# A change to a kernel

A Trainium2 kernel in raw Bass. Each change is traced through the code before it is run; then its result is given, and at the end why.

## The inputs

From the reference program:

~~~python
D_MODEL = 1024
BATCH = 1
SEQ = 256
DEPTH = 2
N_MIXERS = 2
N_MEM = 256
HEAD_DIM = 64
MIX_WIDTH = D_MODEL
MEM_HEADS = 4
MEM_WIDTH = MEM_HEADS * HEAD_DIM
TOK_WIDTH = MIX_WIDTH - MEM_WIDTH
DIFF_HEADS = TOK_WIDTH // (2 * HEAD_DIM)
DIFF_V_DIM = 2 * HEAD_DIM
DIFF_WIDTH = DIFF_HEADS * DIFF_V_DIM
QK_A = DIFF_HEADS * 2 * HEAD_DIM
WIN_Q_HEADS = TOK_WIDTH // HEAD_DIM
WIN_GROUP = 3
WIN_KV_HEADS = WIN_Q_HEADS // WIN_GROUP
WIN_Q_WIDTH = WIN_Q_HEADS * HEAD_DIM
WIN_KV_WIDTH = WIN_KV_HEADS * HEAD_DIM
WIN_WIDTH = WIN_Q_WIDTH
WINDOW = 128
BLOCK = 128
D_FF = 2816
A_IN = 2 * QK_A + DIFF_WIDTH + MEM_WIDTH
B_IN = WIN_Q_WIDTH + 2 * WIN_KV_WIDTH + MEM_WIDTH
N_A = (DEPTH + 1) // 2
N_B = DEPTH // 2
DN_ALPHA = (2 * DEPTH) ** 0.25
DN_BETA = (8 * DEPTH) ** -0.25
LN_EPS = 1e-5
NEG = -1e30
kernel_name = 'hybrid_diffattn_swa_gqa_memory_macaron_deepnorm'
~~~

The reference program's inputs, by name, type and shape:

~~~text
x: float32 [1, 256, 1024]
mem: float32 [1, 256, 1024]
ffn1_w13: float32 [2, 1024, 5632]
ffn1_w2: float32 [2, 2816, 1024]
ln1_g: float32 [2, 1024]
ln1_b: float32 [2, 1024]
w_mem_kv: float32 [2, 1024, 512]
w_out: float32 [2, 1024, 1024]
ln2_g: float32 [2, 1024]
ln2_b: float32 [2, 1024]
ffn2_w13: float32 [2, 1024, 5632]
ffn2_w2: float32 [2, 2816, 1024]
ln3_g: float32 [2, 1024]
ln3_b: float32 [2, 1024]
a_w_in: float32 [1, 1024, 2560]
a_lambda_q1: float32 [1, 64]
a_lambda_k1: float32 [1, 64]
a_lambda_q2: float32 [1, 64]
a_lambda_k2: float32 [1, 64]
a_subln_g: float32 [1, 128]
b_w_in: float32 [1, 1024, 1536]
b_sink: float32 [1, 12]
~~~

## The kernel

This version passes the check below. Parts that the changes do not touch are left out, as marked.

~~~python
import math
from contextlib import ExitStack
import concourse.bass as bass
from concourse import mybir
F32 = mybir.dt.float32
F32R = mybir.dt.float32r
ALU = mybir.AluOpType
ACT = mybir.ActivationFunctionType
AX_X = mybir.AxisListType.X
P = 128
RING = 3
UNIT = 2048
HEAD = 64
# ... lines 14 to 16 left out
WIN_HEADS = 12
# ... lines 18 to 21 left out
LAM_INIT = 0.8 - 0.6 * math.exp(-0.3 * 0)
# ... lines 23 to 35 left out
def plan_mixer(kind):
# ... lines 37 to 47 left out
    pieces = [("proj", name, half) for name in order for half in range(2)]
    pieces += [("out", n, t) for n in OUT_ORDER[:2] for t in range(2)]
    last_proj = 2 * len(order) - 1
    steps = []
    to_score, to_turn, to_multiply, to_cat = [], [], [], list(OUT_ORDER)
    finished, done, to_lo, exped = {}, {}, [], []
    for i, piece in enumerate(pieces + [("end",)]):
# ... lines 55 to 60 stand in the diff
            to_cat = [n for n in to_cat if n not in ready]
        while to_multiply and finished.get(values_of(to_multiply[0][0]), i) < i and to_multiply[0][2] < i:
            g, c, _ = to_multiply.pop(0)
            steps.append(("values", g, c))
            done[g] = i
        steps += [("probs", g) for g in exped]
# ... lines 67 to 72 left out
        while to_turn and to_turn[0][1] + scores_to_turn <= i and len(to_multiply) + len(halves(to_turn[0][0])) <= 2:
            g, _ = to_turn.pop(0)
# ... lines 75 to 99 left out
def build(nc, x_in, mem_in, w13_in, w2_in, ln_g, ln_b, w_mem_kv, w_out, a_w_in, lambdas, subln_g,
          b_w_in, b_sink, out):
    depth, dm, ff2 = w13_in[0].shape
    ff = ff2 // 2
    seq = x_in.shape[1]
    KT = dm // P
    TT = seq // P
# ... lines 107 to 112 left out
    for layer in range(depth):
        for half in range(2):
            ffn_first_unit[layer, half] = len(units)
            units += [(kind, layer, half, n) for kind, n in plan_ffn()]
            if half == 0:
                for step in mixers[layer]:
                    for name in unit_names(step):
                        mixer_unit[layer, name] = len(units)
                        units.append(("proj" if step[0] == "proj" else "out", layer, name, 0))
    dmas_of = lambda unit: {"w13": 2, "w2": 1, "out": 1}.get(
        unit[0], 4 if unit[1] == 1 and unit[2] in ("q0", "q1", "q2") else
# ... lines 124 to 130 stand in the diff
                 or unit[0] == "out" and unit[2] == OUT_ORDER[3]]
    proj_of, n_proj = {}, 0
    ffn_first_proj, projections, cat_needs = {}, [], {}
    job_of, n_jobs = {}, 0
    def new_job(key):
# ... lines 136 to 144 stand in the diff
    act_copies, dve_copies = {}, {}
    for layer in range(depth):
        for half in range(2):
# ... lines 148 to 158 stand in the diff
                        proj_of[layer, step[1]] = n_proj
                        n_proj += 1
                        projections.append(("mixer", (layer, step[1])))
                        if step[1] == "mem_v" or step[1][0] == "v":
# ... lines 163 to 165 left out
                    elif step[0] == "scores":
                        scores_count[layer, step[1]] = n_scores
                        n_scores += 1
                    elif step[0] == "turn":
                        new_job((layer, *step[1:]))
                        values_count[layer, step[1], step[2]] = n_values
                        n_values += 1
                        if kinds[layer] == "A" and step[1] >= 2:
# ... lines 174 to 189 stand in the diff
            return ctx.enter_context(nc.sbuf_tensor(name, shape, dt))
        def sem(name):
            return ctx.enter_context(nc.semaphore(name))
        raw = [sb(f"raw{i}", [P, UNIT]) for i in range(RING)]
        w_hi = [sb(f"w_hi{i}", [P, UNIT], F32R) for i in range(RING)]
        w_lo = [sb(f"w_lo{i}", [P, UNIT], F32R) for i in range(RING)]
        x = sb("x", [P, TT, dm])
        x_t_hi = sb("x_t_hi", [P, KT, seq], F32R)
        x_t_lo = sb("x_t_lo", [P, KT, seq], F32R)
        mem_t_hi = sb("mem_t_hi", [P, KT, seq], F32R)
        mem_t_lo = sb("mem_t_lo", [P, KT, seq], F32R)
        act_hi = sb("act_hi", [P, KT, seq], F32R)
        act_lo = sb("act_lo", [P, KT, seq], F32R)
        wide = sb("wide", [P, TT, dm])
# ... lines 204 to 209 left out
        q_mem = sb("q_mem", [P, 2, seq])
# ... lines 211 to 214 left out
        ident = sb("ident", [P, P])
# ... lines 216 to 230 left out
        sink = sb("sink", [P, WIN_HEADS])
        minus_sink = sb("minus_sink", [P, WIN_HEADS])
        sub_gain = sb("sub_gain", [P, P])
        lam_in = sb("lam_in", [P, 4, HEAD])
        lam_prod = sb("lam_prod", [P, 2, HEAD])
        lam_dot = sb("lam_dot", [P, 2])
        lam_exp = sb("lam_exp", [P, 2])
        minus_lam = sb("minus_lam", [P, 1])
        Y = ctx.enter_context(nc.psum_tensor("Y", [P, TT, dm], F32))
        G = ctx.enter_context(nc.psum_tensor("G", [P, 2, 2, seq], F32))
        T = ctx.enter_context(nc.psum_tensor("T", [P, 2, 512], F32))
        raw_landed = [sem(f"raw_landed{i}") for i in range(RING)]
        hi_made = sem("hi_made")
        lo_made = sem("lo_made")
        unit_used = sem("unit_used")
        silu_made = sem("silu_made")
        gate_steps = sem("gate_steps")
        y_full = sem("y_full")
        turn_full = sem("turn_full")
        turn_copied = sem("turn_copied")
        turn_free = [sem(f"turn_free{i}") for i in range(2)]
        scores_full = sem("scores_full")
        scores_free = sem("scores_free")
        max_made = sem("max_made")
        exp_made = sem("exp_made")
        probs_made = sem("probs_made")
# ... lines 257 to 265 stand in the diff
        var_made = sem("var_made")
# ... lines 267 to 273 stand in the diff
        dist_made = sem("dist_made")
        lam_dotted = sem("lam_dotted")
        lam_exped = sem("lam_exped")
        dve_done = sem("dve_done")
        pool_done = sem("pool_done")
        out_landed = sem("out_landed")
        block = ctx.enter_context(nc.Block())
# ... lines 281 to 288 stand in the diff
                kind, layer, which, n = units[u]
                dst = raw[u % RING]
                done = raw_landed[u % RING]
                if u >= RING:
                    sp.wait_ge(lo_made, at(u - RING + 1, FFN_UNIT_STEP, turn))
                if kind == "w13":
                    src = w13_in[which][layer].rearrange("(k p) n -> p k n", p=P)
# ... lines 296 to 302 stand in the diff
                    src = w.rearrange("(m p) n -> p m n", p=P)
                    to = dst[:, :].rearrange("p (m n) -> p m n", m=2)
                    sp.dma_start(to, src[:, bass.ds(at(2 * pair, 4, turn), 2), :]).then_inc(done, 16)
                else:
                    name = which
                    if name in ("mem_k", "mem_v"):
                        w, cols = w_mem_kv[layer], [(4 * HEAD if name == "mem_v" else 0, 4 * HEAD)]
                    elif layer == 0:
# ... lines 311 to 318 left out
                    else:
# ... lines 320 to 325 left out
                        elif name == "v":
# ... lines 327 to 330 left out
                    src = w.rearrange("(k p) n -> p k n", p=P)
                    to = dst[:, :].rearrange("p (k n) -> p k n", k=KT)
                    at_col = 0
# ... lines 334 to 339 stand in the diff
                    for j in range(FFN_HEAD):
                        load(u0 + j)
                    with sp.Fori(0, FFN_TURNS) as turn:
# ... lines 343 to 346 left out
                    if half == 0:
# ... lines 348 to 350 left out
            norm = 3 * depth - 1
            for t in range(TT):
                for h in range(2):
                    sp.wait_ge(x_made, 4 * norm + 2 * t + h + 1)
                    sp.dma_start(out[0, t * P:(t + 1) * P, h * 512:(h + 1) * 512],
                                 x[:, t, h * 512:(h + 1) * 512]).then_inc(out_landed, 16)
            sp.wait_ge(out_landed, 16 * 2 * TT)
        @block.gpsimd
        def _(pool):
            count = [0]
            def link(ins):
                count[0] += 1
                ins.then_inc(pool_done, 1)
                pool.wait_ge(pool_done, count[0])
# ... lines 365 to 370 left out
            def norm_rstd(norm):
                for t in range(TT):
                    pool.wait_ge(var_made, TT * norm + t + 1)
# ... lines 374 to 388 left out
        def _(act):
            def load_gain(norm):
                i, layer = norm % 3, norm // 3
                buf = norm % 2
                for j, src in enumerate((ln_g[i], ln_b[i])):
                    act.dma_start(gain[buf][:, j, :], src[layer:layer + 1, :].to_broadcast([P, dm]))\
                       .then_inc(gain_landed[buf], 16)
            def split_hi(u, turn=None):
                if u >= n_units:
                    return
                per = 16 * 2 * dmas_of(units[u])
                act.wait_ge(raw_landed[u % RING], at(landed_at[u], per, turn))
# ... lines 401 to 412 stand in the diff
                def after(j, turn=None):
                    kind, n = plan[j]
                    if kind == "w13":
                        p = p0 + n
                        act.wait_ge(unit_used, at(u0 + j + 1, FFN_UNIT_STEP, turn))
                        act.activation(silu[:, p % 2, :], G[:, p % 2, 0, :], ACT.Silu).then_inc(silu_made, 1)
# ... lines 419 to 428 stand in the diff
                for j in range(FFN_HEAD + 6 * FFN_TURNS, 31):
# ... lines 430 to 447 stand in the diff
                    act.wait_ge(lam_dotted, 1)
                    act.activation(lam_exp[:, :], lam_dot[:, :], ACT.Exp).then_inc(lam_exped, 1)
                for step in mixers[layer]:
                    if step[0] == "proj" and step[2] == 1:
                        name = step[1]
                        u, p = mixer_unit[layer, name], proj_of[layer, name]
                        if (layer, name) in act_copies:
# ... lines 455 to 463 left out
                            elif kinds[layer] == "B":
# ... lines 465 to 467 left out
                                last = act.activation(q_k[:, j % 2, :, :], bank, ACT.Copy, scale=scale)
                            else:
                                h = int(name[2])
                                if h >= 2:
                                    act.wait_ge(scores_full, scores_count[layer, 2 + h - 2] + 1)
# ... lines 473 to 478 stand in the diff
                        g = step[1]
                        n = scores_count[layer, g]
# ... lines 481 to 492 left out
                    elif step[0] == "turn":
                        job = job_of[layer, step[1], step[2]]
                        n = values_count[layer, step[1], step[2]]
                        copy_turned(job, probs_t[:, n % 2].rearrange("p a b -> p (a b)"))
                    elif step[0] == "values":
                        if (layer, step[1]) in rms_count:
                            n = rms_count[layer, step[1]]
                            job = job_of[layer, step[1], step[2]]
# ... lines 501 to 503 left out
                            for t in range(TT):
                                act.activation(squares[:, n % 2, t, :], T[:, job % 2, t * P:(t + 1) * P], ACT.Square,
# ... lines 506 to 521 stand in the diff
            for i, v in enumerate(lambdas):
                act.dma_start(lam_in[:, i, :], v[0:1, :].to_broadcast([P, HEAD])).then_inc(small_landed, 16)
            act.dma_start(sub_gain[:, :], subln_g[0:1, :].to_broadcast([P, P])).then_inc(small_landed, 16)
            act.dma_start(sink[:, :], b_sink[0:1, :].to_broadcast([P, WIN_HEADS])).then_inc(small_landed, 16)
            load_gain(0)
            load_gain(1)
            for layer in range(depth):
# ... lines 529 to 535 left out
        def _(dve):
            count = [0]
            def link(ins):
                count[0] += 1
                ins.then_inc(dve_done, 1)
                dve.wait_ge(dve_done, count[0])
            def split_lo(u, turn=None):
                if u >= n_units:
                    return
# ... lines 545 to 560 stand in the diff
                plan = plan_ffn()
                def after(j, turn=None):
                    kind, n = plan[j]
                    if kind == "w13":
                        b, slot, c = (p0 + n) % 2, n % 4, chunk0 + n
                        dve.wait_ge(silu_made, at(c + 1, 4, turn))
                        dve.tensor_tensor(gated[:, b, :], silu[:, b, :], G[:, b, 1, :], ALU.mult)\
                           .then_inc(gate_steps, 1)
                        dve.wait_ge(gate_steps, at(3 * c + 1, 12, turn))
                        dve.tensor_copy(act_hi[:, slot, :], gated[:, b, :]).then_inc(gate_steps, 1)
                        dve.wait_ge(gate_steps, at(3 * c + 2, 12, turn))
                        dve.tensor_tensor(act_lo[:, slot, :], gated[:, b, :], act_hi[:, slot, :].bitcast(F32),
                                          ALU.subtract).then_inc(gate_steps, 1)
# ... lines 574 to 583 stand in the diff
                for j in range(FFN_HEAD + 6 * FFN_TURNS, 31):
                    after(j)
            def norm(n):
# ... lines 587 to 589 left out
                for t in range(TT):
                    halves = [slice(h * 512, (h + 1) * 512) for h in range(2)]
                    for h, part in enumerate(halves):
                        if (t, h) == (TT - 1, 1):
                            dve.wait_ge(unit_used, last_unit[n] + 1)
                        else:
                            dve.wait_ge(y_full, (2 * TT - 1) * n + 2 * t + h + 1)
                        dve.scalar_tensor_tensor(out=wide[:, t, part], in0=Y[:, t, part], scalar=c, in1=x[:, t, part],
                                                 op0=ALU.mult, op1=ALU.add).then_inc(y_read, 1)
                        dve.wait_ge(y_read, 2 * (TT * n + t) + h + 1)
# ... lines 600 to 602 left out
                    dve.tensor_scalar(var_eps[:, t:t + 1], mean_var[:, t, 1:2], LN_EPS / alpha ** 2, None,
                                      ALU.add).then_inc(var_made, 1)
                    for h, part in enumerate(halves):
                        link(dve.scalar_tensor_tensor(out=wide[:, t, part], in0=wide[:, t, part],
                                                      scalar=mean_var[:, t, 0:1], in1=g[:, 0, part],
                                                      op0=ALU.subtract, op1=ALU.mult))
                        if h == 0:
# ... lines 610 to 624 stand in the diff
                    dve.wait_ge(small_landed, 16 * 6)
                    for i in range(2):
                        last = dve.tensor_tensor(lam_prod[:, i, :], lam_in[:, 2 * i, :], lam_in[:, 2 * i + 1, :], ALU.mult)
                    link(last)
                    dve.tensor_reduce(lam_dot[:, :], lam_prod[:, :, :], AX_X, ALU.add).then_inc(lam_dotted, 1)
                    dve.tensor_scalar(minus_sink[:, :], sink[:, :], -1.0, None, ALU.mult)
                    link(dve.tensor_scalar(sub_gain[:, :], sub_gain[:, :], 1.0 - LAM_INIT, None, ALU.mult))
                    dve.wait_ge(lam_exped, 1)
                    link(dve.tensor_tensor(minus_lam[:, :], lam_exp[:, 1:2], lam_exp[:, 0:1], ALU.subtract))
                    link(dve.tensor_scalar(minus_lam[:, :], minus_lam[:, :], -LAM_INIT, None, ALU.add))
                for step in mixers[layer]:
                    if step[0] == "proj" and step[2] == 1:
                        name = step[1]
                        u, p = mixer_unit[layer, name], proj_of[layer, name]
                        if (layer, name) in dve_copies:
                            dve.wait_ge(unit_used, u + 1)
                            if name == "mem_v":
                                dst = v_mem[:, :, :]
                            elif a:
                                dst = v_tok[:, :, 256 * int(name[1]):256 * int(name[1]) + 256]
                            else:
                                dst = v_tok[:, :, 0:256]
                            dve.tensor_copy(dst, G[:, p % 2, :, :]).then_inc(dve_copied, 1)
                    elif step[0] == "lo":
                        split_lo(mixer_unit[layer, step[1]] + RING)
                    elif step[0] == "scores":
# ... lines 651 to 654 left out
                        if n >= PROBS:
                            g_before = [s for s, m in scores_count.items() if m == n - PROBS][0]
                            dve.wait_ge(turn_full, last_job_of(*g_before) + 1)
# ... lines 658 to 702 left out
                    elif step[0] == "values":
                        g, c = step[1:]
                        job, n = job_of[layer, g, c], values_count[layer, g, c]
                        b = scores_count[layer, g] % PROBS
                        bank = T[:, job % 2, :]
                        if (layer, g) in rms_count:
                            r = rms_count[layer, g]
                            dve.wait_ge(rms_made, r + 1)
                            col = (g - 2) * P
# ... lines 712 to 715 left out
                        else:
                            dve.wait_ge(values_full, n + 1)
                            head = WIN_HEADS + 2 * g + c if g < 2 else window_heads(g - 2)[c]
                            for t in range(TT):
                                last = dve.tensor_scalar(
                                    wide[:, t, head * HEAD:(head + 1) * HEAD], bank[:, t * HEAD:(t + 1) * HEAD],
                                    inv[:, b, c, t:t + 1], None, ALU.mult)
# ... lines 723 to 733 stand in the diff
            flat = lambda s: s[:, :, :].rearrange("p a b -> p (a b)")
            link(dve.scalar_tensor_tensor(out=flat(minus_dist), in0=flat(minus_dist), scalar=-1.0,
                                          in1=flat(minus_dist), op0=ALU.mult, op1=ALU.min))
# ... lines 737 to 746 stand in the diff
                norm(3 * layer)
                mixer(layer)
                norm(3 * layer + 1)
                ffn(layer, 1)
                norm(3 * layer + 2)
        @block.tensor
        def _(pe):
            PASSES = [(0, 0), (0, 1), (1, 0)]
            def job_done(job):
                pe.wait_ge(turn_free[job % 2], job // 2 + 1)
# ... lines 757 to 770 stand in the diff
                moving = (src_hi, src_lo)
                view = [w[u % RING][:, :].rearrange("p (k g n) -> p k g n", k=KT, g=2) for w in (w_hi, w_lo)]
                for g in parts:
                    for k in range(KT):
                        if norm is not None and g == 0 and k % 4 == 0:
                            x_turned(norm, k // 4)
                        for i, (wi, xi) in enumerate(PASSES):
                            last = pe.matmul(G[:, p % 2, g, :], view[wi][:, k, g, :], moving[xi][:, k, :],
                                             start=(k == 0 and i == 0), stop=(k == KT - 1 and i == 2))
                if 1 in parts:
                    last.then_inc(unit_used, 1)
# ... lines 782 to 792 left out
            def accumulate(u, slots, t, first, stop=False):
                view = [w[u % RING][:, :].rearrange("p (m n) -> p m n", m=2) for w in (w_hi, w_lo)]
                stationary = (act_hi, act_lo)
                for half in range(2):
# ... lines 797 to 802 left out
                    if stop and (t, half) != (TT - 1, 1):
                        last.then_inc(y_full, 1)
                return last
            def bank_free(p, turn=None):
                if p < 2:
                    return
# ... lines 809 to 847 stand in the diff
                j = FFN_HEAD + 6 * FFN_TURNS
                unit(j)
                unit(j + 1)
                wait_weights(u0 + j + 2)
                pe.wait_ge(gate_steps, 3 * (chunk0 + FF_CHUNKS - 2))
                for t in range(TT):
                    last = accumulate(u0 + j + 2, [(FF_CHUNKS - 4) % 4, (FF_CHUNKS - 3) % 4], t, False)
                    if t == TT - 1:
                        last.then_inc(unit_used, 1)
                    if t == 0:
                        wait_weights(u0 + j + 3)
                        pe.wait_ge(gate_steps, 3 * (chunk0 + FF_CHUNKS))
# ... lines 860 to 872 stand in the diff
                for step in mixers[layer]:
                    if step[0] == "proj":
# ... lines 875 to 882 stand in the diff
                            feature_major(u, p, mem_t_hi, mem_t_lo, (half,))
                        elif name == "mem_v":
                            token_major(u, p, mem_t_hi, mem_t_lo, (half,))
                        elif name[0] == "v":
# ... lines 887 to 898 stand in the diff
                            pe.wait_ge(act_copied, act_copies[layer, f"qk{g - 2}"])
                            q, k = q_k[:, g % 2, 0, :], q_k[:, g % 2, 1, :]
# ... lines 901 to 912 left out
                    elif step[0] == "turn":
                        g, c = step[1:]
                        job = job_of[layer, g, c]
# ... lines 916 to 923 left out
                        last.then_inc(turn_full, 1)
                    elif step[0] == "values":
                        g, c = step[1:]
                        job, n = job_of[layer, g, c], values_count[layer, g, c]
                        pe.wait_ge(turn_copied, job + 1)
                        if g < 2:
                            pe.wait_ge(dve_copied, dve_copies[layer, "mem_v"])
# ... lines 931 to 939 left out
                        for t in range(TT):
                            for kt in range(TT):
                                last = pe.matmul(T[:, job % 2, t * width:(t + 1) * width],
                                                 probs_t[:, n % 2, kt, t * P:(t + 1) * P], v[:, kt, :],
                                                 start=(kt == 0), stop=(kt == TT - 1))
# ... lines 945 to 951 stand in the diff
                        for m in range(2):
                            for t in range(TT):
# ... lines 954 to 967 stand in the diff
                        last = accumulate(u, [2 * kp, 2 * kp + 1], t, first)
                        if t == 1:
                            last.then_inc(unit_used, 1)
                    elif step[0] == "outs":
                        for t in range(TT):
                            for kp in step[1:]:
# ... lines 974 to 996 stand in the diff
_INS = ["x", "mem", "ffn1_w13", "ffn1_w2", "ln1_g", "ln1_b", "w_mem_kv", "w_out", "ln2_g", "ln2_b",
# ... lines 998 to 1016 left out
~~~

## The check

Each version is built for the chip and then run in the instruction-level simulator with its race detector on. The run must end, and the outputs must be finite and agree with the reference within bounds. A version can fail by a data race, a semaphore race, a deadlock, NaN or inf, wrong values, a read of memory that it has not written, or a refusal by the build. The simulator fills memory that was never written with NaN and refuses most reads of bytes that still belong to an earlier tile.

## Change 1, to the kernel above

~~~diff
--- before.py
+++ after.py
@@ -55,6 +55,10 @@
         last = piece[0] == "end"
         if not last:
             steps.append(piece)
+        if piece == ("proj", "mem_k", 1):
+            steps.append(("turn_x", 0))
+        if piece == ("proj", "mem_v", 0):
+            steps.append(("turn_x", 1))
         if i >= last_proj:
             ready = [n for n in to_cat if all(done.get(g, i) < i for g in head_groups(kind, n))][:2]
             steps += [("cat", n) for n in ready]
@@ -124,7 +128,7 @@
         2 if unit[1] == 0 and str(unit[2]).startswith("qk") else 1)
     landed_at, total = [], [0] * RING
     for n, unit in enumerate(units):
-        total[n % RING] += 16 * dmas_of(unit)
+        total[n % RING] += 16 * (dmas_of(unit) - (n == 0))
         landed_at.append(total[n % RING])
     n_units = len(units)
     last_unit = [n for n, unit in enumerate(units) if unit[0] == "w2" and unit[3] == FF_CHUNKS // 2 - 1
@@ -136,9 +140,15 @@
         nonlocal n_jobs
         job_of[key] = n_jobs
         n_jobs += 1
-    for key in [("x", -1, t, h) for t in range(TT) for h in range(2)] + [("mem", t, h) for t in range(TT) for h in range(2)]:
-        new_job(key)
-    cat_of = {}
+    g_turn_of = {}
+    def new_g_turn(key):
+        nonlocal n_proj
+        g_turn_of[key] = (n_proj, len(g_turn_of))
+        projections.append(("turning", len(g_turn_of) - 1))
+        n_proj += 1
+    for t in range(TT):
+        for h in range(2):
+            new_job(("mem", t, h))
     values_count, n_values = {}, 0
     rms_count, n_rms = {}, 0
     scores_count, n_scores = {}, 0
@@ -148,11 +158,6 @@
             ffn_first_proj[layer, half] = n_proj
             n_proj += FF_CHUNKS
             projections += [("chunk", FF_CHUNKS * (2 * layer + half) + f) for f in range(FF_CHUNKS)]
-            norm = 3 * layer + 2 * half
-            if norm < 3 * depth - 1:
-                for t in range(TT):
-                    for h in range(2):
-                        new_job(("x", norm, t, h))
             if half == 0:
                 for step in mixers[layer]:
                     if step[0] == "proj" and step[2] == 0:
@@ -174,16 +179,11 @@
                             rms_count[layer, step[1]] = n_rms
                             n_rms += 1
                     elif step[0] == "cat":
-                        cat_of[layer, step[1]] = (n_proj, len(cat_of))
-                        projections.append(("cat", len(cat_of) - 1))
-                        n_proj += 1
+                        new_g_turn(("cat", layer, step[1]))
                         heads_jobs = [j for key, j in job_of.items() if len(key) == 3 and key[0] == layer
                                       and key[1] in head_groups(kinds[layer], step[1])]
                         cat_needs[layer, step[1]] = [max(j for j in heads_jobs if j % 2 == b)
                                                      for b in range(2) if any(j % 2 == b for j in heads_jobs)]
-                for t in range(TT):
-                    for h in range(2):
-                        new_job(("x", 3 * layer + 1, t, h))
     ctx = ExitStack()
     with ctx:
         def sb(name, shape, dt=F32):
@@ -257,9 +257,9 @@
         values_full = sem("values_full")
         squares_made = sem("squares_made")
         rms_made = sem("rms_made")
-        cat_full = sem("cat_full")
-        cat_hi_made = sem("cat_hi_made")
-        cat_made = sem("cat_made")
+        g_turn_full = sem("g_turn_full")
+        g_turn_hi = sem("g_turn_hi")
+        g_turn_lo = sem("g_turn_lo")
         act_copied = sem("act_copied")
         dve_copied = sem("dve_copied")
         y_read = sem("y_read")
@@ -267,7 +267,13 @@
         rstd_made = sem("rstd_made")
         x_made = sem("x_made")
         gain_landed = [sem(f"gain_landed{i}") for i in range(2)]
-        x_landed = sem("x_landed")
+        x_turn_full = sem("x_turn_full")
+        x_turn_hi = sem("x_turn_hi")
+        x_turn_lo = sem("x_turn_lo")
+        x_landed = [sem(f"x_landed{t}") for t in range(TT)]
+        gate0_landed = sem("gate0_landed")
+        gate0_hi_made = sem("gate0_hi_made")
+        gate0_lo_made = sem("gate0_lo_made")
         mem_landed = sem("mem_landed")
         small_landed = sem("small_landed")
         ident_made = sem("ident_made")
@@ -281,8 +287,14 @@
         def at(value, per_turn, turn):
             return value if turn is None else value + turn * per_turn
         FFN_UNIT_STEP = 6
-        def norm_after_ffn(layer, half):
-            return 3 * layer + 2 * half
+        def x_turn(n, t, h):
+            return 2 * TT * (n + 1) + 2 * t + h
+        def gate_of(unit):
+            return unit[:, :].rearrange("p (k g n) -> p g k n", k=KT, g=2)[:, 0]
+        def up_of(unit):
+            return unit[:, :].rearrange("p (k g n) -> p g k n", k=KT, g=2)[:, 1]
+        def mem_tile_after(layer, half, j):
+            return {3: [0], 4: [1]}.get(j, []) if (layer, half) == (0, 0) else []
         @block.sync
         def _(sp):
             def load(u, turn=None):
@@ -296,7 +308,8 @@
                     to = dst[:, :].rearrange("p (k g n) -> p g k n", k=KT, g=2)
                     for g in range(2):
                         col = at(g * ff + n * P, 4 * P, turn)
-                        sp.dma_start(to[:, g], src[:, :, bass.ds(col, P)]).then_inc(done, 16)
+                        sp.dma_start(to[:, g], src[:, :, bass.ds(col, P)])\
+                          .then_inc(gate0_landed if (u, g) == (0, 0) else done, 16)
                 elif kind in ("w2", "out"):
                     w = w2_in[which][layer] if kind == "w2" else w_out[layer]
                     pair = n if kind == "w2" else which
@@ -334,6 +347,8 @@
                     for col, width in cols:
                         sp.dma_start(to[:, :, at_col:at_col + width], src[:, :, col:col + width]).then_inc(done, 16)
                         at_col += width
+            for t in range(TT):
+                sp.dma_start(x[:, t, :], x_in[0, t * P:(t + 1) * P, :]).then_inc(x_landed[t], 16)
             for layer in range(depth):
                 for half in range(2):
                     u0 = ffn_first_unit[layer, half]
@@ -401,12 +416,15 @@
                 if u >= RING:
                     act.wait_ge(unit_used, at(u - RING + 1, FFN_UNIT_STEP, turn))
                 act.activation(w_hi[u % RING][:, :], raw[u % RING][:, :], ACT.Copy).then_inc(hi_made, 1)
-            def copy_turned(job, dst, shape=None):
+            def copy_turned(job, dst):
                 act.wait_ge(turn_full, job + 1)
-                src = T[:, job % 2, :]
-                if shape:
-                    src = src.rearrange("p (a b) -> p a b", a=shape)
-                act.activation(dst, src, ACT.Copy).then_inc(turn_copied, 1)
+                act.activation(dst, T[:, job % 2, :], ACT.Copy).then_inc(turn_copied, 1)
+            def x_hi(n, t):
+                for h in range(2):
+                    act.wait_ge(x_turn_full, x_turn(n, t, h) + 1)
+                    act.activation(x_t_hi[:, 4 * h:4 * h + 4, t * P:(t + 1) * P],
+                                   Y[:, t, h * 512:(h + 1) * 512].rearrange("p (a b) -> p a b", a=4),
+                                   ACT.Copy).then_inc(x_turn_hi, 1)
             def ffn(layer, half):
                 u0, p0 = ffn_first_unit[layer, half], ffn_first_proj[layer, half]
                 plan = plan_ffn()
@@ -419,10 +437,13 @@
                     split_hi(u0 + j + RING, turn)
                 for j in range(FFN_HEAD):
                     after(j)
-                if (layer, half) == (0, 0):
-                    for t in range(TT):
+                    for t in mem_tile_after(layer, half, j):
                         for h in range(2):
-                            copy_turned(job_of["mem", t, h], mem_t_hi[:, 4 * h:4 * h + 4, t * P:(t + 1) * P], 4)
+                            job = job_of["mem", t, h]
+                            act.wait_ge(turn_full, job + 1)
+                            act.activation(mem_t_hi[:, 4 * h:4 * h + 4, t * P:(t + 1) * P],
+                                           T[:, job % 2, :].rearrange("p (a b) -> p a b", a=4),
+                                           ACT.Copy).then_inc(turn_copied, 1)
                 with act.Fori(0, FFN_TURNS) as turn:
                     for j in range(FFN_HEAD, FFN_HEAD + 6):
                         after(j, turn)
@@ -430,18 +451,12 @@
                     after(j)
             def norm(n):
                 if n < 3 * depth - 1:
-                    if n % 3 == 0:
-                        split_hi(last_unit[n] + RING - 1)
-                        split_hi(last_unit[n] + RING)
                     for t in range(TT):
+                        split_hi(last_unit[n] + RING - 1 + t)
                         if n % 3:
-                            split_hi(last_unit[n] + RING - 1 + t)
-                        for h in range(2):
-                            copy_turned(job_of["x", n, t, h],
-                                        x_t_hi[:, 4 * h:4 * h + 4, t * P:(t + 1) * P], 4)
+                            x_hi(n, t)
                     if n + 2 < 3 * depth:
-                        load_gain_after = x_made
-                        act.wait_ge(load_gain_after, 4 * (n + 1))
+                        act.wait_ge(x_made, 4 * (n + 1))
                         load_gain(n + 2)
             def mixer(layer):
                 if kinds[layer] == "A":
@@ -473,6 +488,8 @@
                                 act.activation(q_k[:, h % 2, 0, :], bank[:, 0, :], ACT.Copy, scale=scale)
                                 last = act.activation(q_k[:, h % 2, 1, :], bank[:, 1, :], ACT.Copy)
                             last.then_inc(act_copied, 1)
+                    elif step[0] == "turn_x":
+                        x_hi(3 * layer, step[1])
                     elif step[0] == "hi":
                         split_hi(mixer_unit[layer, step[1]] + RING)
                     elif step[0] == "exp":
@@ -506,16 +523,17 @@
                                                accum_out=rms_sq[:, n % 2, t:t + 1]).then_inc(squares_made, 1)
                     elif step[0] == "cat":
                         kp = step[1]
-                        p, c = cat_of[layer, kp]
-                        act.wait_ge(cat_full, c + 1)
+                        p, c = g_turn_of["cat", layer, kp]
+                        act.wait_ge(g_turn_full, c + 1)
                         act.activation(act_hi[:, 2 * kp:2 * kp + 2, :], G[:, p % 2, :, :],
-                                       ACT.Copy).then_inc(cat_hi_made, 1)
+                                       ACT.Copy).then_inc(g_turn_hi, 1)
             for t in range(TT):
-                act.dma_start(x[:, t, :], x_in[0, t * P:(t + 1) * P, :]).then_inc(x_landed, 16)
-            for t in range(TT):
-                for h in range(2):
-                    copy_turned(job_of["x", -1, t, h], x_t_hi[:, 4 * h:4 * h + 4, t * P:(t + 1) * P], 4)
-            for u in range(RING):
+                x_hi(-1, t)
+            act.wait_ge(gate0_landed, 16)
+            act.activation(gate_of(w_hi[0]), gate_of(raw[0]), ACT.Copy).then_inc(gate0_hi_made, 1)
+            act.wait_ge(raw_landed[0], landed_at[0])
+            act.activation(up_of(w_hi[0]), up_of(raw[0]), ACT.Copy).then_inc(hi_made, 1)
+            for u in range(1, RING):
                 split_hi(u)
             for t in range(TT):
                 act.dma_start(wide[:, t, :], mem_in[0, t * P:(t + 1) * P, :]).then_inc(mem_landed, 16)
@@ -545,16 +563,13 @@
                 dve.wait_ge(hi_made, at(u + 1, FFN_UNIT_STEP, turn))
                 dve.tensor_tensor(w_lo[u % RING][:, :], raw[u % RING][:, :],
                                   w_hi[u % RING][:, :].bitcast(F32), ALU.subtract).then_inc(lo_made, 1)
-            def turned_lo(job, hi, lo, shape=None):
-                dve.wait_ge(turn_copied, job + 1)
-                src = T[:, job % 2, :]
-                if shape:
-                    src = src.rearrange("p (a b) -> p a b", a=shape)
-                dve.tensor_tensor(lo, src, hi.bitcast(F32), ALU.subtract).then_inc(turn_free[job % 2], 1)
-            def x_turned_lo(key, hi, lo):
-                _, t, h = key[-3:]
-                part = (slice(None), slice(4 * h, 4 * h + 4), slice(t * P, (t + 1) * P))
-                turned_lo(job_of[key], hi[part], lo[part], 4)
+            def x_lo(n):
+                for h in range(2):
+                    for t in range(TT):
+                        part = (slice(None), slice(4 * h, 4 * h + 4), slice(t * P, (t + 1) * P))
+                        dve.wait_ge(x_turn_hi, x_turn(n, t, h) + 1)
+                        dve.tensor_tensor(x_t_lo[part], Y[:, t, h * 512:(h + 1) * 512].rearrange("p (a b) -> p a b", a=4),
+                                          x_t_hi[part].bitcast(F32), ALU.subtract).then_inc(x_turn_lo, 1)
             def ffn(layer, half):
                 u0, p0 = ffn_first_unit[layer, half], ffn_first_proj[layer, half]
                 chunk0 = FF_CHUNKS * (2 * layer + half)
@@ -574,10 +589,14 @@
                     split_lo(u0 + j + RING, turn)
                 for j in range(FFN_HEAD):
                     after(j)
-                if (layer, half) == (0, 0):
-                    for t in range(TT):
+                    for t in mem_tile_after(layer, half, j):
                         for h in range(2):
-                            x_turned_lo(("mem", t, h), mem_t_hi, mem_t_lo)
+                            part = (slice(None), slice(4 * h, 4 * h + 4), slice(t * P, (t + 1) * P))
+                            job = job_of["mem", t, h]
+                            dve.wait_ge(turn_copied, job + 1)
+                            dve.tensor_tensor(mem_t_lo[part], T[:, job % 2, :].rearrange("p (a b) -> p a b", a=4),
+                                              mem_t_hi[part].bitcast(F32), ALU.subtract)\
+                               .then_inc(turn_free[job % 2], 1)
                 with dve.Fori(0, FFN_TURNS) as turn:
                     for j in range(FFN_HEAD, FFN_HEAD + 6):
                         after(j, turn)
@@ -610,15 +629,13 @@
                             dve.wait_ge(rstd_made, TT * n + t + 1)
                         dve.scalar_tensor_tensor(out=x[:, t, part], in0=wide[:, t, part], scalar=rstd[:, t:t + 1],
                                                  in1=g[:, 1, part], op0=ALU.mult, op1=ALU.add).then_inc(x_made, 1)
-                    if n % 3 == 0:
-                        split_lo(last_unit[n] + RING - 1 + t)
+                    if n % 3 == 0 and t == 0:
+                        split_lo(last_unit[n] + RING - 1)
                 if n < 3 * depth - 1:
-                    for t in range(TT):
-                        for h in range(2):
-                            x_turned_lo(("x", n, t, h), x_t_hi, x_t_lo)
+                    x_lo(n)
                 if n % 3:
                     split_lo(last_unit[n] + RING - 1)
-                    split_lo(last_unit[n] + RING)
+                split_lo(last_unit[n] + RING)
             def mixer(layer):
                 a = kinds[layer] == "A"
                 if a:
@@ -723,11 +740,11 @@
                         last.then_inc(turn_free[job % 2], 1)
                     elif step[0] == "cat":
                         kp = step[1]
-                        p, c = cat_of[layer, kp]
-                        dve.wait_ge(cat_hi_made, c + 1)
+                        p, c = g_turn_of["cat", layer, kp]
+                        dve.wait_ge(g_turn_hi, c + 1)
                         dve.tensor_tensor(act_lo[:, 2 * kp:2 * kp + 2, :], G[:, p % 2, :, :],
                                           act_hi[:, 2 * kp:2 * kp + 2, :].bitcast(F32),
-                                          ALU.subtract).then_inc(cat_made, 1)
+                                          ALU.subtract).then_inc(g_turn_lo, 1)
             def last_job_of(layer, g):
                 return max(j for key, j in job_of.items() if key[:2] == (layer, g) and len(key) == 3)
             dve.wait_ge(dist_made, 1)
@@ -737,10 +754,14 @@
             link(dve.tensor_scalar(flat(minus_dist_win), flat(minus_dist), -float(WINDOW), NEG,
                                    ALU.is_lt, ALU.mult))
             link(dve.tensor_tensor(flat(minus_dist_win), flat(minus_dist_win), flat(minus_dist), ALU.add))
-            for t in range(TT):
-                for h in range(2):
-                    x_turned_lo(("x", -1, t, h), x_t_hi, x_t_lo)
-            for u in range(RING):
+            x_lo(-1)
+            dve.wait_ge(gate0_hi_made, 1)
+            dve.tensor_tensor(gate_of(w_lo[0]), gate_of(raw[0]), gate_of(w_hi[0]).bitcast(F32),
+                              ALU.subtract).then_inc(gate0_lo_made, 1)
+            dve.wait_ge(hi_made, 1)
+            dve.tensor_tensor(up_of(w_lo[0]), up_of(raw[0]), up_of(w_hi[0]).bitcast(F32),
+                              ALU.subtract).then_inc(lo_made, 1)
+            for u in range(1, RING):
                 split_lo(u)
             for layer in range(depth):
                 ffn(layer, 0)
@@ -757,14 +778,23 @@
             def start_job(job):
                 if job >= 2:
                     job_done(job - 2)
-            def turn_x(key, src):
-                _, t, h = key[-3:]
-                job = job_of[key]
-                start_job(job)
-                for k in range(4):
-                    col = (4 * h + k) * P
-                    last = pe.transpose(T[:, job % 2, k * P:(k + 1) * P], src[:, t, col:col + P], ident[:, :])
-                last.then_inc(turn_full, 1)
+            def turn_x(n, t):
+                for h in range(2):
+                    if n >= 0:
+                        pe.wait_ge(x_made, 4 * n + 2 * t + h + 1)
+                    for k in range(4 * h, 4 * h + 4):
+                        last = pe.transpose(Y[:, t, k * P:(k + 1) * P], x[:, t, k * P:(k + 1) * P], ident[:, :])
+                    last.then_inc(x_turn_full, 1)
+            def turn_mem(t):
+                for h in range(2):
+                    job = job_of["mem", t, h]
+                    start_job(job)
+                    for k in range(4):
+                        col = (4 * h + k) * P
+                        last = pe.transpose(T[:, job % 2, k * P:(k + 1) * P], wide[:, t, col:col + P], ident[:, :])
+                    last.then_inc(turn_full, 1)
+            def x_turned(n, h):
+                pe.wait_ge(x_turn_lo, 2 * TT * (n + 1) + TT * (h + 1))
             def wait_weights(u, turn=None):
                 pe.wait_ge(lo_made, at(u + 1, FFN_UNIT_STEP, turn))
             def feature_major(u, p, src_hi, src_lo, parts=(0, 1), norm=None):
@@ -809,39 +839,42 @@
                 stage, which = projections[p - 2]
                 if stage == "chunk":
                     pe.wait_ge(gate_steps, at(3 * which + 1, 12, turn))
-                elif stage == "cat":
-                    pe.wait_ge(cat_made, which + 1)
+                elif stage == "turning":
+                    pe.wait_ge(g_turn_lo, which + 1)
                 elif which in act_copies:
                     pe.wait_ge(act_copied, act_copies[which])
                 else:
                     pe.wait_ge(dve_copied, dve_copies[which])
-            def ffn(layer, half, y_done):
+            def ffn(layer, half):
                 u0, p0 = ffn_first_unit[layer, half], ffn_first_proj[layer, half]
                 chunk0 = FF_CHUNKS * (2 * layer + half)
                 plan = plan_ffn()
                 def unit(j, turn=None):
                     kind, n = plan[j]
                     u = u0 + j
+                    norm = 3 * layer + 2 * half - 1 if j == 0 else None
+                    if u == 0:
+                        pe.wait_ge(gate0_lo_made, 1)
+                        bank_free(p0)
+                        feature_major(u, p0, x_t_hi, x_t_lo, (0,), norm)
+                        wait_weights(u)
+                        feature_major(u, p0, x_t_hi, x_t_lo, (1,))
+                        return
                     wait_weights(u, turn)
                     if kind == "w13":
                         bank_free(p0 + n, turn)
-                        feature_major(u, p0 + n, x_t_hi, x_t_lo,
-                                      norm=3 * layer + 2 * half - 1 if j == 0 else None)
+                        feature_major(u, p0 + n, x_t_hi, x_t_lo, norm=norm)
                     else:
                         pe.wait_ge(gate_steps, at(3 * (chunk0 + 2 * n + 2), 12, turn))
                         slots = [(2 * n) % 4, (2 * n + 1) % 4]
-                        if n == 0 and y_done:
-                            pe.wait_ge(y_read, y_done)
                         for t in range(TT):
                             last = accumulate(u, slots, t, first=(turn is None and n == 0))
                         last.then_inc(unit_used, 1)
                 for j in range(FFN_HEAD):
                     unit(j)
-                if (layer, half) == (0, 0):
-                    pe.wait_ge(mem_landed, 16 * TT)
-                    for t in range(TT):
-                        for h in range(2):
-                            turn_x(("mem", t, h), wide)
+                    for t in mem_tile_after(layer, half, j):
+                        pe.wait_ge(mem_landed, 16 * TT)
+                        turn_mem(t)
                 with pe.Fori(0, FFN_TURNS) as turn:
                     for j in range(FFN_HEAD, FFN_HEAD + 6):
                         unit(j, turn)
@@ -860,13 +893,6 @@
                     last = accumulate(u0 + j + 3, [(FF_CHUNKS - 2) % 4, (FF_CHUNKS - 1) % 4], t, False, True)
                     if t == TT - 1:
                         last.then_inc(unit_used, 1)
-            def turn_norm(n):
-                for t in range(TT):
-                    for h in range(2):
-                        pe.wait_ge(x_made, 4 * n + 2 * t + h + 1)
-                        turn_x(("x", n, t, h), x)
-            def x_turned(n, h):
-                job_done(job_of["x", n, TT - 1, h])
             def mixer(layer):
                 a = kinds[layer] == "A"
                 norm = 3 * layer
@@ -875,8 +901,6 @@
                         _, name, half = step
                         u, p = mixer_unit[layer, name], proj_of[layer, name]
                         if half == 0:
-                            if name == "q_mem":
-                                turn_norm(norm)
                             wait_weights(u)
                             bank_free(p)
                         if name == "mem_k":
@@ -887,12 +911,13 @@
                             token_major(u, p, x_t_hi, x_t_lo, (half,))
                         else:
                             feature_major(u, p, x_t_hi, x_t_lo, (half,), norm if name == "q_mem" else None)
+                    elif step[0] == "turn_x":
+                        turn_x(norm, step[1])
                     elif step[0] == "scores":
                         g = step[1]
                         n = scores_count[layer, g]
                         b = n % 2
                         if g < 2:
-                            pe.wait_ge(y_read, 2 * TT * (norm + 1))
                             pe.wait_ge(act_copied, act_copies[layer, "q_mem"])
                             q, k = q_mem[:, g, :], k_mem[:, g, :]
                         elif a:
@@ -945,7 +970,7 @@
                         last.then_inc(values_full, 1)
                     elif step[0] == "cat":
                         kp = step[1]
-                        p, _ = cat_of[layer, kp]
+                        p, _ = g_turn_of["cat", layer, kp]
                         for job_before in cat_needs[layer, kp]:
                             job_done(job_before)
                         bank_free(p)
@@ -954,14 +979,14 @@
                                 col = (2 * kp + m) * P
                                 last = pe.transpose(G[:, p % 2, m, t * P:(t + 1) * P],
                                                     wide[:, t, col:col + P], ident[:, :])
-                        last.then_inc(cat_full, 1)
+                        last.then_inc(g_turn_full, 1)
                     elif step[0] == "out":
                         _, kp, t = step
                         u = mixer_unit[layer, kp]
                         first = kp == OUT_ORDER[0]
                         if t == 0:
                             wait_weights(u)
-                            pe.wait_ge(cat_made, cat_of[layer, kp][1] + 1)
+                            pe.wait_ge(g_turn_lo, g_turn_of["cat", layer, kp][1] + 1)
                         if first:
                             pe.wait_ge(scores_free, max(m for (l, _), m in scores_count.items()
                                                         if l == layer and m % 2 == t) + 1)
@@ -974,23 +999,24 @@
                                 u = mixer_unit[layer, kp]
                                 if t == 0:
                                     wait_weights(u)
-                                    pe.wait_ge(cat_made, cat_of[layer, kp][1] + 1)
+                                    pe.wait_ge(g_turn_lo, g_turn_of["cat", layer, kp][1] + 1)
                                 is_last = kp == step[2]
                                 last = accumulate(u, [2 * kp, 2 * kp + 1], t, False, is_last)
                                 if t == TT - 1:
                                     last.then_inc(unit_used, 1)
             pe.wait_ge(ident_made, 1)
-            pe.wait_ge(x_landed, 16 * TT)
             for t in range(TT):
-                for h in range(2):
-                    turn_x(("x", -1, t, h), x)
+                pe.wait_ge(x_landed[t], 16)
+                turn_x(-1, t)
             for layer in range(depth):
-                ffn(layer, 0, 2 * TT * 3 * layer)
+                ffn(layer, 0)
                 mixer(layer)
-                turn_norm(3 * layer + 1)
-                ffn(layer, 1, 2 * TT * (3 * layer + 2))
+                for t in range(TT):
+                    turn_x(3 * layer + 1, t)
+                ffn(layer, 1)
                 if layer < depth - 1:
-                    turn_norm(3 * layer + 2)
+                    for t in range(TT):
+                        turn_x(3 * layer + 2, t)
 def window_heads(g):
     first = g % 3 + 6 * (g // 3)
     return first, first + WIN_GROUP
~~~

### Trace

1. Hunks, in order.
 - `plan_mixer`: new steps `("turn_x", 0)` after `mem_k` half 1 and `("turn_x", 1)` after `mem_v` half 0.
 - `landed_at`: unit 0 counts one DMA less on `raw_landed[0]`.
 - Jobs: x jobs vanish, leaving mem jobs 0 to 3 and then the mixer's; `cat_of` becomes `g_turn_of`, stage name "turning".
 - Semaphores: `g_turn_*`, `x_turn_full/hi/lo`, per-tile `x_landed[t]`, `gate0_*`.
 - Helpers: `x_turn`, `gate_of`, `up_of`, `mem_tile_after`.
 - SP: gate half of unit 0 on its own semaphore; x loads move here from ACT.
 - ACT: `x_hi` reads PSUM `Y` instead of `T`; mem copies follow j = 3 and 4; `norm` calls `x_hi` only `if n % 3`; `mixer` handles `turn_x`; unit 0 is split in two.
 - DVE: `x_lo` reads `Y`; `norm` calls it for every n below 5; the second `split_lo` moves after it.
 - PE: `turn_x` transposes into `Y`; `y_read` waits go from `ffn` and from scores; `turn_norm` goes.

2. Unit 0. SP's gate DMA adds 16 to `gate0_landed` and its up DMA adds 16 to `raw_landed[0]`. `total[0]` = 16*(2-1) = 16, so `landed_at[0]` = 16. Could unit 3 reach that slot early? Its load needs `lo_made` >= 1, which comes from the up-half subtract after that wait. `hi_made` and `lo_made` each still rise once for unit 0. PE waits on `gate0_lo_made` for part 0 and `wait_weights(0)` for part 1. The counts agree.

3. Y as transpose target. `Y` is [128, 2, 1024] fp32, 4 banks, and each (t, h) is 512 fp32, one bank. With G at 2 banks and T at 2, that makes 8. `turn_x(n, t)` waits for `x_made` >= 4n+2t+h+1. DVE issues that increment after waiting on `y_read` for both halves of tile t, so the bank's old sums have been read. The operands are PE writing PSUM, and ACT and DVE each reading one PSUM input, all permitted by the Trainium skill's PSUM page.

4. Removed `y_read` waits. Before `ffn` starts a sum in `Y`, PE has passed `x_turned(norm, 1)`, that is `x_turn_lo` >= 4(n+1)+4, all four DVE reads. Each DVE read waits on `x_turn_hi` for the same bank, so ACT's reads are also covered. For n = -1 the values are 2 at k = 0 and 4 at k = 4. Scores g = 0 follow the `q_mem` projection, which holds the same wait. No bank is overwritten while it is still being read.

5. Mem tiles. PE's tail handles four units after `FFN_HEAD + 6*FFN_TURNS`, out of 22 + 11 = 33, so that sum is 29 and `FFN_HEAD` is at least 5. Both j = 3 and j = 4 are reached. Job 2 waits for `turn_free[0]` >= 1, given by DVE after its own j = 3. PE runs unit 3, `turn_mem(0)`, unit 4, `turn_mem(1)`; ACT and DVE keep the same order, with no cycle visible here.

6. Weights at norm 0. `last_unit` is 32, so `mem_k` is unit 33 if it comes first in the left-out order. It is split by `after(30)`, which handles 30+3. ACT's `norm(0)` splits 34 and 35 high; DVE splits 34 low at t = 0 and 35 low after `x_lo(0)`. PE can therefore do `mem_k`, `turn_x` 0, `mem_v` half 0 and `turn_x` 1 without 35. The remaining question is whether `x_lo(0)` can finish.

7. Who feeds `x_lo(0)`? DVE runs `norm(3 * layer)` and then `mixer(layer)`. Inside `norm(0)`, `if n < 3 * depth - 1: x_lo(n)` holds (0 < 5). Its first wait is `dve.wait_ge(x_turn_hi, x_turn(n, t, h) + 1)` with `x_turn(0,0,0)` = 4*1+0 = 4, so it needs 5. The prologue `x_hi(-1, t)` calls give exactly 4. The fifth must come from ACT's `x_hi(0, 0)`.

8. Where does ACT issue `x_hi(0, 0)`? Not in `norm(0)`, because `if n % 3:` is false for n = 0. It is only in `elif step[0] == "turn_x": x_hi(3 * layer, step[1])`, inside `for step in mixers[layer]`. In front of that loop stands `if kinds[layer] == "A":` with `act.wait_ge(lam_dotted, 1)` and the `lam_exp` activation.

9. Who increments `lam_dotted`? Only DVE, through `dve.tensor_reduce(lam_dot[:, :], ...).then_inc(lam_dotted, 1)`, in the prelude of DVE's `mixer(layer)`, after `norm(3 * layer)` returns. Hence DVE sits in `x_lo(0)` at `x_turn_hi` = 4, waiting for 5; ACT sits at `lam_dotted` = 0, waiting for 1. Each engine's own stream cannot run past its wait. DVE can reach the prelude only after `x_lo(0)`.

10. Is layer 0 of kind A? The `kinds` line is left out. `dmas_of` gives layer 0 units named "qk…" and layer 1 units "q0" to "q2"; scores of kind A use `qk{g - 2}`, and ACT's kind A copies use the qk names. `LAM_INIT` uses depth index 0. So layer 0 is A. ACT's per-layer lines 529 to 535 are also left out, but any `x_hi` for norm 0 goes through `mixer`, behind the wait.

11. Did the earlier version have this cycle? Its ACT `norm(n)` ran `copy_turned(job_of["x", n, t, h], ...)` for n = 0 as well, before `mixer`. DVE could then finish `norm(0)` and reach `lam_dotted`. Moving the copy behind the prelude closes the loop.

12. Remaining places. PE passes `turn_x(0, 0)` and `turn_x(0, 1)`, then stops at `q_mem`, for `lo_made` of unit 35. SP stops on `lo_made` as well. Nothing else increments `x_turn_hi` or `lam_dotted`. `bank_free` with "turning" waits `which + 1` on `g_turn_lo`, matching the old cat count. Whether `unit_names` accepts a `turn_x` step lies in left-out lines.

13. Weighing: the buffers, counts and PSUM banks hold. The ACT and DVE cycle at layer 0's mixer involves no timing and is met on every schedule. The forecast is a deadlock: DVE waiting in `x_lo(0)` for `x_turn_hi`, and ACT waiting for `lam_dotted`.

Verdict before the run: it deadlocks (chance of passing: 3 in 100).

### Result

The version deadlocked.

~~~text
DeadlockException: Deadlock detected!
simulate(): machine quiescent with 31 timeline(s) still parked — deadlock:
  core 0 I-1639: parked on SemWait { wait: SyncWait { sync_type: semaphore, id: 133, ant_name: Some("x_turn_hi"), wait_mode: sem_ge_imm, wait_value: Some(5), wait_reg: None }, receive_overhead_ns: 7 }
  core 0 I-173: parked on SemWait { wait: SyncWait { sync_type: semaphore, id: 104, ant_name: Some("lo_made"), wait_mode: sem_ge_imm, wait_value: Some(36), wait_reg: None }, receive_overhead_ns: 0 }
  core 0 I-3492: parked on SemWait { wait: SyncWait { sync_type: semaphore, id: 104, ant_name: Some("lo_made"), wait_mode: sem_ge_imm, wait_value: Some(36), wait_reg: None }, receive_overhead_ns: 12 }
  core 0 I-590: parked on SemWait { wait: SyncWait { sync_type: semaphore, id: 119, ant_name: Some("squares_made"), wait_mode: sem_ge_imm, wait_value: Some(2), wait_reg: None }, receive_overhead_ns: 35 }
[cut]
~~~

## Trying a fix

Steps 7 to 9 found it: DVE is parked on `x_turn_hi` >= 5. ACT can give that increment before it waits on `lam_dotted`. Issuing the `lam_exp` block after the last `x_hi` of the mixer supplies this order and keeps `turn_x` where the change put it.

~~~diff
--- before.py
+++ after.py
@@ -460,7 +460,4 @@
                         load_gain(n + 2)
             def mixer(layer):
-                if kinds[layer] == "A":
-                    act.wait_ge(lam_dotted, 1)
-                    act.activation(lam_exp[:, :], lam_dot[:, :], ACT.Exp).then_inc(lam_exped, 1)
                 for step in mixers[layer]:
                     if step[0] == "proj" and step[2] == 1:
@@ -491,4 +488,7 @@
                     elif step[0] == "turn_x":
                         x_hi(3 * layer, step[1])
+                        if kinds[layer] == "A" and step[1] == TT - 1:
+                            act.wait_ge(lam_dotted, 1)
+                            act.activation(lam_exp[:, :], lam_dot[:, :], ACT.Exp).then_inc(lam_exped, 1)
                     elif step[0] == "hi":
                         split_hi(mixer_unit[layer, step[1]] + RING)
~~~

ACT raises `x_turn_hi` to 8 without DVE's prelude, so DVE can finish `x_lo(0)`, split unit 35, make `lam_dotted` and receive `lam_exped`. The `mem_k` copy before `turn_x` needs only PE's projection. No count or buffer changes. The risk is a left-out step before `turn_x` 1 that needs DVE's mixer, or a later fault that the deadlock hid; neither is visible in the printed lines, so a pass is likely. Chance of passing: 85 in 100.

The patched version passed the check.

The run confirms that the patched version ends without a race and with outputs within bounds; it was not run on a chip. The patch cures the fault: ACT finishes its part of the norm 0 handoff before it waits for DVE's prelude. No part of the change is given up, but the `lam_exp` activation now follows both norm 0 tiles. Raising `lam_dotted` ahead of `x_lo(0)` on DVE would also break the loop.

## Why change 1 failed

The deciding rule comes from the code: a queue cannot pass its own wait, so two engines stay parked on every schedule if each holds, behind its own wait, the increment that the other waits for. Before the change, ACT's norm 0 copies stood in `norm`, ahead of the `lam_dotted` wait in `mixer`.

On a chip this would hang as well; the Trainium skill's page on debugging hangs lists unsatisfiable semaphore waits as a cause (not run).

The trace in hindsight. The forecast was right, and steps 7 to 9, which decided it, hold. The printed part of the message shows DVE's wait on `x_turn_hi` but not ACT's wait on `lam_dotted`; the patch, which moves only that wait and its activation, ties the deadlock to it. The two `lo_made` 36 waits bear out steps 6 and 12. Step 10 inferred from unit names that layer 0 is kind A, the `kinds` line being left out; the deadlock and its repair fit that. Step 6 assumed that `mem_k` is unit 33; the 36 fits `q_mem` as unit 35. Step 12's doubt about `unit_names` closes: the build finished, and the patched version keeps the `turn_x` steps.

To carry over. When an engine's share of a handoff moves into a later phase, list the waits now in front of it, and check whether any is raised only after the partner engine has waited for that same handoff.
